# A change to a kernel

A Trainium2 kernel in Tile. Each change is traced through the code before it is run; then its result is given, and at the end why.

## The inputs

From the reference program:

~~~python
D_MODEL = 1024
BATCH = 1
SEQ = 2048
DEPTH = 1
N_MEM = 256
RMS_EPS = 1e-6
RG_HEADS = 8
RG_HEAD_DIM = 64
RG_W = RG_HEADS * RG_HEAD_DIM
CONV_WIDTH = 4
LRU_C = 8.0
DA_HEADS = 4
DA_HEAD_DIM = 64
DA_V_DIM = 2 * DA_HEAD_DIM
DA_W = DA_HEADS * DA_V_DIM
LAYER_INDEX = 1
LAMBDA_INIT = 0.8 - 0.6 * math.exp(-0.3 * (LAYER_INDEX - 1))
Q_BLOCK = 128
XA_HEADS = 4
XA_HEAD_DIM = 128
XA_W = XA_HEADS * XA_HEAD_DIM
D_MIX = RG_W + DA_W + XA_W
IN_SPLITS = [RG_W, RG_W,
             DA_HEADS * 2 * DA_HEAD_DIM, DA_HEADS * 2 * DA_HEAD_DIM,
             DA_W, DA_W,
             XA_W, XA_W]
D_IN = sum(IN_SPLITS)
kernel_name = "hymba_style_rglru_diffattn_memxattn_layer"
_first_inputs = setup_inputs
_narrow_inputs = setup_inputs
~~~

The reference program's inputs, by name, type and shape:

~~~text
x: float32 [1, 2048, 1024]
mem: float32 [1, 256, 1024]
g_pre: float32 [1024]
g_mem: float32 [1024]
w_in: float32 [1024, 4096]
w_mem_kv: float32 [1024, 1024]
conv_w: float32 [4, 512]
conv_b: float32 [512]
w_rg_a: float32 [8, 64, 64]
b_rg_a: float32 [512]
w_rg_x: float32 [8, 64, 64]
b_rg_x: float32 [512]
lru_lambda: float32 [512]
lambda_q1: float32 [64]
lambda_k1: float32 [64]
lambda_q2: float32 [64]
lambda_k2: float32 [64]
g_subln: float32 [128]
w_out: float32 [1536, 1024]
g_post: float32 [1024]
~~~

## The kernel

This version passes the check below. Parts that the changes do not touch are left out, as marked.

~~~python
import math
from contextlib import ExitStack
import concourse.bass as bass
import concourse.tile as tile
from concourse import mybir
from concourse._compat import with_exitstack
from concourse.masks import make_identity
F32 = mybir.dt.float32
F32R = mybir.dt.float32r
AF = mybir.ActivationFunctionType
ALU = mybir.AluOpType
AX = mybir.AxisListType
D = 1024
SEQ = 2048
KB = D // 128
CH = 512
NCH = SEQ // CH
NT = SEQ // 128
NMEM = 256
EPS = 1e-6
LAMBDA_INIT = 0.8 - 0.6 * math.exp(-0.3 * 0.0)
# ... lines 22 to 39 stand in the diff
    tc: tile.TileContext,
    x: bass.AP,
    mem: bass.AP,
    w_in: bass.AP,
    w_mem: bass.AP,
    w_out: bass.AP,
    w_rg: bass.AP,
    vecs: bass.AP,
    lams: bass.AP,
    g_post: bass.AP,
    out: bass.AP,
):
    nc = tc.nc
    PS = bass.MemoryType.PSUM
    const = ctx.enter_context(tc.tile_pool(name="const", bufs=1))
    tiny = ctx.enter_context(tc.tile_pool(name="tiny", bufs=3))
    big = ctx.enter_context(tc.tile_pool(name="big", bufs=6))
# ... lines 57 to 64 stand in the diff
    psO = ctx.enter_context(tc.tile_pool(name="psO", bufs=1, space=PS))
    psT = ctx.enter_context(tc.tile_pool(name="psT", bufs=2, space=PS))
    dr = ctx.enter_context(tc.tile_pool(name="dr", bufs=1, space=bass.MemoryType.DRAM))
    def f4(name, shape=(128, 1024), dt=F32, pool=p4):
        return pool.tile(list(shape), dt, tag="f4", name=name)
    def f2(name, shape=(128, 516), dt=F32, pool=p2):
        return pool.tile(list(shape), dt, tag="f2", name=name)
    def bigt(name, shape, dt=F32R):
        return big.tile(list(shape), dt, tag="big", name=name)
# ... lines 74 to 79 left out
    def ps_t(name, shape=(128, 512)):
        return psT.tile(list(shape), F32, tag="T", name=name)
    def asf(ap):
        return ap.bitcast(F32)
    QD = [[dr.tile([2, 3, 64, CH], F32, name=f"QD{h}{c}") for c in range(NCH)] for h in range(4)]
    KD = [[dr.tile([2, 2, 64, CH], F32, name=f"KD{h}{c}") for c in range(NCH)] for h in range(4)]
    VD = [[dr.tile([128, 2, 4, 128], F32, name=f"VD{h}{c}") for c in range(NCH)] for h in range(4)]
    GD = [[dr.tile([128, CH], F32, name=f"GD{h}{c}") for c in range(NCH)] for h in range(4)]
    KMD = dr.tile([4, 128, 1024], F32, name="KMD")
    YD = [[dr.tile([4, 128, 4, 128], F32, name=f"YD{g}{c}") for c in range(NCH)] for g in range(3)]
# ... lines 90 to 96 stand in the diff
    nlam = const.tile([128, 1], F32, name="nlam")
    epsb = const.tile([128, 1], F32, name="epsb")
    nsp8 = const.tile([128, 4], F32, name="nsp8")
    nsp16 = const.tile([128, 4], F32, name="nsp16")
    gsub = const.tile([128, 1], F32, name="gsub")
    tinyb = const.tile([128, 1], F32, name="tinyb")
    nbias = const.tile([128, 8], F32, name="nbias")
    carry = const.tile([128, 4], F32, name="carry")
# ... lines 105 to 112 stand in the diff
            out=cmask, in_=cmask, pattern=[[-1, 128]], compare_op=ALU.is_ge,
            fill=NEG, base=0, channel_multiplier=1)
        nc.vector.memset(epsb, EPS)
# ... lines 116 to 121 stand in the diff
        nc.vector.tensor_mul(s, lv[:, :, 0, :], lv[:, :, 1, :])
        nc.vector.tensor_reduce(out=d, in_=s, op=ALU.add, axis=AX.X)
# ... lines 124 to 130 stand in the diff
        nc.scalar.activation(z, ab, AF.Exp, scale=-1.0)
        nc.vector.tensor_scalar_add(s1, z, 2.0)
        nc.vector.reciprocal(s1, s1)
        nc.vector.tensor_mul(s1, s1, z)
        nc.vector.tensor_mul(s2, s1, s1)
        nc.vector.memset(acc, 2.0 / 15)
        for n in (13, 11, 9, 7, 5, 3, 1):
            nc.vector.tensor_mul(acc, acc, s2)
            nc.vector.tensor_scalar_add(acc, acc, 2.0 / n)
        nc.vector.tensor_mul(acc, acc, s1)
        nc.vector.tensor_scalar_max(neg, neg, 0.0)
# ... lines 142 to 149 stand in the diff
        nc.tensor.matmul(o, w, xx, start=start, stop=stop)
        now[0] += max(o.free_size(), 256) / 2400.0
    def transpose(o, i):
        nc.tensor.transpose(o, i, ident)
        now[0] += 0.109
    def spawn(gen, delay=0.0):
        streams.append([now[0] + delay, gen])
    def store(fn, delay):
        def go():
            fn()
            return
            yield
        spawn(go(), delay)
    def pump():
        busy = True
        while busy:
            busy = False
            for st in list(streams):
                if st[0] <= now[0]:
# ... lines 169 to 171 left out
                    else:
                        st[0] = now[0] + d
                    busy = True
    def drain(cond=None):
        pump()
        while streams and not (cond is not None and cond()):
            now[0] = max(now[0], min(st[0] for st in streams))
            pump()
    def split_weight(raw, hi, lo, eng=nc.gpsimd):
        nc.scalar.copy(hi, raw)
        eng.tensor_sub(lo, raw, asf(hi))
    def mm3(o, wh, wl, xh, xl, first, last):
# ... lines 184 to 241 stand in the diff
            row = [f2(name, (128, 512), pool=pe) for _ in range(2)]
            for j in range(2):
                nc.sync.dma_start(row[j], src[i * 128:(i + 1) * 128, j * 512:(j + 1) * 512])
            ts.append(row)
# ... lines 246 to 284 stand in the diff
                w = wcv[i0 + kb // 2]
                if p < 2:
                    cs = slice(half * 128, half * 128 + 128)
                    mm3(o, w[:, 0, kb % 2, cs], w[:, 1, kb % 2, cs],
                        memT[0][:, kb, :], memT[1][:, kb, :], kb == 0, kb == KB - 1)
                else:
# ... lines 291 to 296 stand in the diff
            else:
                cs = slice((p - 2) * 256, (p - 2) * 256 + 256)
                hi, lo = vmh[:, half, cs], vml[:, half, cs]
            nc.scalar.copy(hi, o)
# ... lines 301 to 308 stand in the diff
    state = {}
    def ev_qk(h, c, which, o):
        t = f4("qkhl", (128, 2, CH), F32R)
        if which == 0:
            nc.scalar.activation(t[:, 0], o, AF.Copy, scale=DA_SCALE)
            nc.vector.scalar_tensor_tensor(t[:, 1], o, DA_SCALE, asf(t[:, 0]), op0=ALU.mult, op1=ALU.subtract)
        else:
            nc.scalar.copy(t[:, 0], o)
            nc.vector.tensor_sub(t[:, 1], o, asf(t[:, 0]))
        def st():
            for k in range(2):
                rows = asf(t[k * 64:(k + 1) * 64])
                dst = (QD, KD)[which][h][c][k]
                nc.sync.dma_start(dst[0:2].rearrange("l r t -> r l t"), rows)
                if which == 0:
                    nc.sync.dma_start(dst[2], rows[:, 0, :])
        store(st, 3.0)
    def ev_v(hp, c, half, o):
        t = f4("vhl", (128, 2, 2, 2, 128), F32R)
        ov = o.rearrange("p (t h d) -> p h t d", t=2, h=2)
        for hh in range(2):
            nc.scalar.copy(t[:, 0, hh], ov[:, hh])
            nc.vector.tensor_sub(t[:, 1, hh], ov[:, hh], asf(t[:, 0, hh]))
# ... lines 332 to 335 left out
    def ev_g(hp, c, half, o):
# ... lines 337 to 343 left out
    def load_km():
        for i, n in enumerate(("kmh", "kml", "vmh", "vml")):
            t = state[n] = f4(n, (128, 4, 256) if i < 2 else (128, 2, 512), F32R)
            nc.sync.dma_start(asf(t).rearrange("p a b -> p (a b)"), KMD[i])
    def ev_xa(h, c, which, o):
        if which == 0:
            sg = f2("xag", (128, CH))
            sigmoid(sg, o)
            nc.vector.tensor_mul(sg, o, sg)
            state["xag"] = sg
            return
        sg = state.pop("xag")
        q = f4("xaq", (128, 2, CH), F32R)
        nc.scalar.copy(q[:, 0], o)
        nc.vector.tensor_sub(q[:, 1], o, asf(q[:, 0]))
        state["xa_live"] = state.get("xa_live", 0) + 1
        spawn(xa_steps(h, c, q, sg), 1.6)
    def xa_steps(h, c, q, sg):
        kmh, kml, vmh, vml = (state[n] for n in ("kmh", "kml", "vmh", "vml"))
        P = f4("xap", (128, 4, 256))
        nm = tiny.tile([128, 4], F32, tag="xam", name="xam")
        l = tiny.tile([128, 4], F32, tag="xal", name="xal")
        for j in range(2):
            s = ps_s("xas", (128, 2, 256))
            for b in range(2):
                i = 2 * j + b
# ... lines 370 to 381 stand in the diff
        yield 5.5
        o = None
        es = slice(h * 128, h * 128 + 128)
        for m in range(2):
            t = ps_t("xat")
            for i in range(4):
# ... lines 388 to 395 stand in the diff
            mm3(o, vmh[:, m, es], vml[:, m, es], hi, lo, m == 0, m == 1)
        nc.vector.tensor_mul(sg, o, sg)
        store(lambda: store_y(2, h, c, sg), 3.0)
        state["xa_live"] -= 1
    def rg_weights():
        raw = f4("rgraw", (128, 1024))
        nc.sync.dma_start(raw, w_rg)
        state["rgh"] = f4("rgh", (128, 4, 2, 128), F32R)
        state["rgl"] = f4("rgl", (128, 4, 2, 128), F32R)
        split_weight(raw, state["rgh"].rearrange("p a b c -> p (a b c)"),
                     state["rgl"].rearrange("p a b c -> p (a b c)"))
    def ev_rg(b, c, which, o):
        if which == 0:
            if c % 2:
                drain(lambda: not state["xa_live"])
            xr = f2("xr")
            if c == 0:
                nc.gpsimd.memset(xr[:, 0:3], 0.0)
            else:
                nc.gpsimd.tensor_copy(xr[:, 0:3], halo[:, b, :])
            nc.scalar.copy(xr[:, 3:515], o)
# ... lines 417 to 427 stand in the diff
            nc.gpsimd.tensor_sub(xh[:, 1], xc[:, 0:CH], asf(xh[:, 0]))
            state["xc"] = xc, xh
            return
        xc, xh = state.pop("xc")
# ... lines 432 to 437 stand in the diff
            yield 0.5
        if "rgh" not in state:
            rg_weights()
            yield 5.0
        ri = f4("ri", (128, 2, CH))
# ... lines 443 to 473 stand in the diff
            kt[h, 0] = [t[:, i, :].rearrange("p (c t) -> p c t", c=2) for i in range(2)]
            vt[h, 0] = [t[:, 2 + i, :].rearrange("p (l t e) -> p l t e", l=2, t=4) for i in range(2)]
            for i in range(2):
# ... lines 477 to 485 stand in the diff
                room["kv"] -= 1
                t = bigt("kv", (128, 4, 1024))
                if what == 0:
                    kt[h, 1] = [t[:, i, :].rearrange("p (c t) -> p c t", c=2) for i in range(4)]
                    for i in range(4):
                        keys(h, i, kt[h, 1][i])
                    kready[h, 1] = now[0] + 7.0
                else:
                    vt[h, 1] = [t[:, i, :].rearrange("p (l t e) -> p l t e", l=2, t=4) for i in range(4)]
                    for i in range(4):
                        nc.sync.dma_start(asf(vt[h, 1][i]), VD[h][i])
    def load_q2(h, qb):
        t = f2("q2", (128, 2, 2, 128), F32R)
        cs = slice((qb % 4) * 128, (qb % 4) * 128 + 128)
# ... lines 500 to 522 stand in the diff
                nk = (kend + 511) // 512
                nm = tiny.tile([128, 2, nk], F32, tag="nm", name="nm")
                l = tiny.tile([128, 2, nk], F32, tag="l", name="l")
                e = {}
                for kc in range(nk):
                    w = min(512, kend - 512 * kc)
                    while room["e"] < 2:
                        yield 0.4
                    room["e"] -= 2
                    for c in range(2):
                        e[kc, c] = f2("e", (128, 512), pool=pe)
# ... lines 534 to 576 stand in the diff
            prev = None
            def pv(kp, hi, lo):
                for k in range(2):
                    kb = 2 * kp + k
                    last = kb == 2 * pr + 1
                    cs = slice(k * 256, k * 256 + (128 if last else 256))
                    ot = o[:, 128:256] if last else o
                    v = vs[kb // 4]
                    mm3(ot, v[:, 0, kb % 4, :], v[:, 1, kb % 4, :], hi[:, cs], lo[:, cs], kb == 0, last)
            for kp in range(pr + 1):
                t = ps_t("pt")
                hl = pt_p.tile([128, 2, 512], F32R, tag="pt", name="pthl")
                hi, lo = hl[:, 0, :], hl[:, 1, :]
                n = 0
                for k in range(2):
                    kb = 2 * kp + k
                    ks = slice((kb % 4) * 128, (kb % 4) * 128 + 128)
                    for b in range(2):
# ... lines 595 to 608 stand in the diff
                room["kv"] += 1
            A = f2("oa", (128, 2, 256))
            gt = f2("gt", (128, 256))
            c, j = divmod(pr, 2)
            nc.sync.dma_start(gt, GD[h][c][:, j * 256:j * 256 + 256])
            nc.scalar.copy(A[:, 0, :], o)
            nc.gpsimd.tensor_mul(A[:, 1, :], A[:, 0, :], A[:, 0, :])
            B = f2("sq", (128, 2, 256), F32R)
            nc.scalar.copy(B[:, 0, :], A[:, 1, :])
            nc.gpsimd.tensor_sub(B[:, 1, :], A[:, 1, :], asf(B[:, 0, :]))
            nc.gpsimd.tensor_mul(A[:, 0, :], A[:, 0, :], gt)
            spawn(subln(h, pr, A, B), SS_WAIT)
            yield 0.5
    def subln(h, pr, A, B):
        c, j = divmod(pr, 2)
        s = ps_t("ss", (128, 256))
        mm(s, ones_r, B[:, 0, :], True, False)
        mm(s, ones_r, B[:, 1, :], False, True)
        r = A[:, 1, :]
        nc.scalar.activation(r, s, AF.Ln, scale=1.0 / 128, bias=epsb)
        nc.scalar.activation(r, r, AF.Exp, scale=-0.5)
        nc.vector.scalar_tensor_tensor(r, A[:, 0, :], gsub, r, op0=ALU.mult, op1=ALU.mult)
        yield 3.0
# ... lines 632 to 640 stand in the diff
            for u in range(4):
                hooks.get((p, u), lambda: None)()
                c, half = chunks[u // 2], u % 2
                while c not in ready:
                    drain(lambda: c in ready)
                o = ps_m("ip")
                hh, hl = hnT[c]
                steps = []
                for kb in range(KB):
                    w = wcv[ip + kb // 2]
                    if kind == "v":
                        for t in range(2):
                            tk = slice((2 * half + t) * 128, (2 * half + t + 1) * 128)
                            ot = o[:, t * 256:(t + 1) * 256]
                            steps.append((t, kb, ot, hh[:, kb, tk], hl[:, kb, tk], w[:, 0, kb % 2, :],
                                          w[:, 1, kb % 2, :]))
                    else:
# ... lines 658 to 700 stand in the diff
            t = [[f4("wo", (128, D), F32R, pw if kb < 3 else p4) for kb in range(4)] for _ in range(2)]
        else:
# ... lines 703 to 719 stand in the diff
    gp = [f2("gp", (128, 512)) for _ in range(2)]
    for j in range(2):
        nc.sync.dma_start(gp[j], g_post[j * 512:(j + 1) * 512].unsqueeze(0).to_broadcast([128, 512]))
    GRP = (0, 2, 1)
    def y_ready(tt, grp):
        return grp != 1 or all((h, tt // 2) in normed for h in range(4))
    def get_y(tt, grp):
        if (tt, grp) not in grans:
            drain(lambda: y_ready(tt, grp))
            grans[tt, grp] = y_granule(tt, grp)
        return grans[tt, grp]
    for tt in range(NT):
        res = f4("res")
        ss = tiny.tile([128, 2], F32, tag="oss", name="oss")
        os = [None, None]
        order = [(half, grp) for half in range(2) for grp in GRP] if tt else \
                [(half, grp) for grp in GRP for half in range(2)]
        for half, grp in order:
            cs = slice(half * 512, half * 512 + 512)
            g, wt = get_y(tt, grp), wout[grp]
            if os[half] is None:
                os[half] = ps_m("po")
            o = os[half]
            for kb in range(4):
                mm3(o, g[:, 0, kb, :], g[:, 1, kb, :], wt[0][kb][:, cs], wt[1][kb][:, cs],
# ... lines 745 to 755 left out
        xt = f4("xres")
# ... lines 757 to 759 left out
        for j in range(2):
            cs = slice(j * 512, (j + 1) * 512)
# ... lines 762 to 764 left out
def kernel(**inputs):
# ... lines 766 to 776 left out
    def cols(v, n):
# ... lines 778 to 784 left out
    vecs = _np.concatenate([
# ... lines 786 to 789 left out
    lams = _np.stack([a["lambda_q1"], a["lambda_k1"], a["lambda_q2"], a["lambda_k2"]])
# ... lines 791 to 803 left out
    for name, v in feeds:
        v = _np.ascontiguousarray(v)
        arrays[f"in_{name}_dram"] = v
        args.append(nc.dram_tensor(f"in_{name}_dram", v.shape, _mybir.dt.from_np(v.dtype),
                                   kind="ExternalInput").ap())
    args.append(nc.dram_tensor("out_0_dram", (SEQ, D), _mybir.dt.from_np(_np.dtype("float32")),
                               kind="ExternalOutput").ap())
# ... lines 811 to 815 left out
~~~

## The check

Each version is built for the chip and then run in the instruction-level simulator with its race detector on. The run must end, and the outputs must be finite and agree with the reference within bounds. A version can fail by a data race, a semaphore race, a deadlock, NaN or inf, wrong values, a read of memory that it has not written, or a refusal by the build. The simulator fills memory that was never written with NaN and refuses most reads of bytes that still belong to an earlier tile. Tile gives a tile its slot at its first write; tiles of one tag take their slots in the order in which the code first writes them, while other ready work may be reordered; a deadlock over slots is found when the kernel is built.

## Change 1, to the kernel above

~~~diff
--- before.py
+++ after.py
@@ -22,18 +22,22 @@
 XA_SCALE = 128.0 ** -0.5
 DA_SCALE = 0.125
 NEG = -1e30
-S_PACE, S_GAP, T_GAP, P_WAIT, SS_WAIT = 2.5, 1.2, 1.4, 6.5, 5.0
-N_E = 12
+S_PACE, S_GAP, T_GAP, P_WAIT, SS_WAIT, PRIO, PRS, PRX, PRN, PRM, PRW, PRR, PRC, SP2, PW2, TG2, Z0, SP3, PW3, TG3, NE, XT_GAP, SQ_GAP, X1P, X1W, SPX, PWX, TGX = 3.2, 1.2, 2.2, 6.5, 5.0, 1000, 500, 500, 0, 300, 0, -200, 0, 2.8, 6.5, 2.2, 8, 2.4, 6.5, 2.2, 12, 1.0, 1.7, 1, 12.0, 2.4, 6.5, 2.2
+N_E = int(NE)
 PAIRS = (
     [("qk", h, (8 + h, 12 + h)) for h in (0, 1)]
-    + [("v", 0, (16, 17))]
+    + [("v", 0, (16, 17)), ("g", 0, (20, 21))]
     + [("qk", h, (8 + h, 12 + h)) for h in (2, 3)]
-    + [("v", 1, (18, 19)), ("g", 0, (20, 21)), ("g", 1, (22, 23))]
+    + [("v", 1, (18, 19)), ("g", 1, (22, 23))]
     + [("xa", h, (28 + h, 24 + h)) for h in range(4)]
     + [("rg", b, (b, 4 + b)) for b in range(4)]
 )
+ORDER_A = tuple(range(16))
+ORDER_B = (0, 8, 1, 9, 2, 10, 3, 11, 4, 12, 5, 13, 6, 14, 7, 15)
+NX = 13
 MEM_PAIRS = [(0, 1), (2, 3), (4, 5), (6, 7)]
-V_GPRE, V_GMEM, V_CW, V_CB, V_BA, V_BX, V_LRU, V_SUB, V_N = 0, 8, 16, 32, 36, 40, 44, 48, 49
+V_GPRE, V_GMEM, V_CW = 0, 8, 16
+V_CB, V_BA, V_BX, V_LRU, V_SUB, V_N = 16, 20, 24, 28, 32, 49
 @with_exitstack
 def hybrid_layer(
     ctx: ExitStack,
@@ -57,8 +61,8 @@
     pe = ctx.enter_context(tc.tile_pool(name="pe", bufs=N_E))
     pw = ctx.enter_context(tc.tile_pool(name="pw", bufs=6))
     p4 = ctx.enter_context(tc.tile_pool(name="p4", bufs=7))
+    praw = ctx.enter_context(tc.tile_pool(name="praw", bufs=3))
     pt_p = ctx.enter_context(tc.tile_pool(name="pt", bufs=2))
-    praw = ctx.enter_context(tc.tile_pool(name="praw", bufs=3))
     p2 = ctx.enter_context(tc.tile_pool(name="p2", bufs=9))
     psM = ctx.enter_context(tc.tile_pool(name="psM", bufs=2, space=PS))
     psS = ctx.enter_context(tc.tile_pool(name="psS", bufs=3, space=PS))
@@ -90,7 +94,8 @@
     ident = const.tile([128, 128], F32, name="ident")
     ones_r = const.tile([128, 128], F32R, name="ones_r")
     cmask = const.tile([128, 128], F32, name="cmask")
-    vec = const.tile([128, V_N], F32, name="vec")
+    vec = const.tile([128, V_CW], F32, name="vec")
+    vec2 = const.tile([128, V_N - V_CW], F32, name="vec2")
     lam_in = f2("lam_in", (128, 4, 64))
     lam_s = f2("lam_s", (128, 2, 64))
     sp = const.tile([128, 6, 4], F32, name="sp")
@@ -105,8 +110,7 @@
     halo = const.tile([128, 4, 3], F32, name="halo")
     def setup():
         nc.scalar.preload_act_table_set("natural_log_exp_and_others")
-        nc.scalar.dma_start(vec, vecs)
-        nc.scalar.dma_start(lam_in, lams.unsqueeze(0).to_broadcast([128, 4, 64]))
+        nc.scalar.dma_start(vec, vecs[:, 0:V_CW])
         make_identity(nc, ident)
         nc.gpsimd.memset(cmask, 0.0)
         nc.gpsimd.affine_select(
@@ -116,6 +120,8 @@
         nc.vector.memset(tinyb, 1e-37)
         nc.vector.tensor_scalar(ones_r, ident, 0.0, 1.0, op0=ALU.mult, op1=ALU.add)
     def setup2():
+        nc.sync.dma_start(lam_in, lams.unsqueeze(0).to_broadcast([128, 4, 64]))
+        nc.sync.dma_start(vec2, vecs[:, V_CW:V_N])
         s = lam_s
         d = sp[:, 0, 0:2]
         lv = lam_in.rearrange("p (a b) d -> p a b d", b=2)
@@ -124,7 +130,7 @@
         nc.scalar.activation(d, d, AF.Exp)
         nc.vector.tensor_sub(nlam, d[:, 1:2], d[:, 0:1])
         nc.vector.tensor_scalar_add(nlam, nlam, -LAMBDA_INIT)
-        L = vec[:, V_LRU:V_LRU + 4]
+        L = vec2[:, V_LRU:V_LRU + 4]
         neg, ab, z, s1, s2, acc = (sp[:, i, :] for i in range(6))
         nc.vector.tensor_scalar_mul(neg, L, -1.0)
         nc.vector.tensor_max(ab, L, neg)
@@ -142,8 +148,8 @@
         nc.vector.tensor_add(acc, acc, neg)
         nc.vector.tensor_scalar_mul(nsp8, acc, -8.0)
         nc.vector.tensor_scalar_mul(nsp16, acc, -16.0)
-        nc.vector.tensor_scalar_mul(nbias, vec[:, V_BA:V_BA + 8], -1.0)
-        nc.vector.tensor_scalar_mul(gsub, vec[:, V_SUB:V_SUB + 1], 1.0 - LAMBDA_INIT)
+        nc.vector.tensor_scalar_mul(nbias, vec2[:, V_BA:V_BA + 8], -1.0)
+        nc.vector.tensor_scalar_mul(gsub, vec2[:, V_SUB:V_SUB + 1], 1.0 - LAMBDA_INIT)
     now = [0.0]
     streams = []
     def mm(o, w, xx, start, stop):
@@ -184,58 +190,69 @@
         mm(o, wh, xh, first, False)
         mm(o, wl, xh, False, False)
         mm(o, wh, xl, False, last)
-    def rsqrt_mean(r, ss, n):
+    def rsqrt_mean(r, ss, n, eng=nc.gpsimd):
         v = tiny.tile(list(r.shape), F32, tag="rsv", name="rsv")
         t = tiny.tile(list(r.shape), F32, tag="rst", name="rst")
-        nc.gpsimd.tensor_scalar(v, ss, 1.0 / n, EPS, op0=ALU.mult, op1=ALU.add)
+        eng.tensor_scalar(v, ss, 1.0 / n, EPS, op0=ALU.mult, op1=ALU.add)
         nc.scalar.activation(r, v, AF.Ln)
         nc.scalar.activation(r, r, AF.Exp, scale=-0.5)
-        nc.gpsimd.tensor_mul(t, r, r)
-        nc.gpsimd.tensor_mul(t, t, v)
-        nc.gpsimd.tensor_scalar(t, t, -0.5, 1.5, op0=ALU.mult, op1=ALU.add)
-        nc.gpsimd.tensor_mul(r, r, t)
+        eng.tensor_mul(t, r, r)
+        eng.tensor_mul(t, t, v)
+        eng.tensor_scalar(t, t, -0.5, 1.5, op0=ALU.mult, op1=ALU.add)
+        eng.tensor_mul(r, r, t)
     def sigmoid(o, z, nb=0.0):
         nc.scalar.activation(o, z, AF.Exp, scale=-1.0, bias=nb)
         nc.scalar.activation(o, o, AF.Ln, bias=1.0)
         nc.scalar.activation(o, o, AF.Exp, scale=-1.0)
-    def norm_rows(tiles):
+    def norm_rows(tiles, eng=nc.gpsimd):
+        for _ in norm_steps(tiles, eng):
+            pass
+    def norm_steps(tiles, eng=nc.gpsimd):
         n = len(tiles)
         ss = tiny.tile([128, n, 2], F32, tag="ss", name="ss")
         for i, row in enumerate(tiles):
             for j, p in enumerate(row):
                 junk = f4("junk", (128, 512))
                 nc.scalar.activation(junk, p, AF.Square, accum_out=ss[:, i, j:j + 1])
+                yield SQ_GAP
         r = tiny.tile([128, n], F32, tag="rs", name="rs")
-        nc.gpsimd.tensor_add(r, ss[:, :, 0], ss[:, :, 1])
-        rsqrt_mean(r, r, D)
-        for i, row in enumerate(tiles):
-            for p in row:
-                nc.vector.tensor_scalar_mul(p, p, r[:, i:i + 1])
+        with tc.high_priority(offset=2000):
+            eng.tensor_add(r, ss[:, :, 0], ss[:, :, 1])
+            rsqrt_mean(r, r, D, eng)
+            for i, row in enumerate(tiles):
+                for p in row:
+                    nc.vector.tensor_scalar_mul(p, p, r[:, i:i + 1])
     def transpose_norm(tiles, dst, gcol):
         n = len(tiles)
-        for kb in range(KB):
-            t = ps_t("xt", (128, n, 128))
-            for i in range(n):
-                transpose(t[:, i, :], tiles[i][kb // 4][:, (kb % 4) * 128:(kb % 4) * 128 + 128])
-            tf = t.rearrange("p a b -> p (a b)")
-            g = vec[:, gcol + kb:gcol + kb + 1]
-            nc.scalar.activation(dst[0][:, kb, :], tf, AF.Copy, scale=g)
-            nc.vector.scalar_tensor_tensor(dst[1][:, kb, :], tf, g, asf(dst[0][:, kb, :]),
-                                           op0=ALU.mult, op1=ALU.subtract)
-            yield 1.0
-    wsrc = [w_mem[i] for i in range(16)] + [w_in[i] for i in range(64)] * 2
+        per = 4 // n
+        for k0 in range(0, KB, per):
+            t = ps_t("xt", (128, per, n, 128))
+            for kb in range(k0, k0 + per):
+                for i in range(n):
+                    transpose(t[:, kb - k0, i, :], tiles[i][kb // 4][:, (kb % 4) * 128:(kb % 4) * 128 + 128])
+            with tc.high_priority(offset=2000):
+                for kb in range(k0, k0 + per):
+                    tf = t[:, kb - k0].rearrange("p a b -> p (a b)")
+                    g = vec[:, gcol + kb:gcol + kb + 1]
+                    nc.scalar.activation(dst[0][:, kb, :], tf, AF.Copy, scale=g)
+                    nc.vector.scalar_tensor_tensor(dst[1][:, kb, :], tf, g, asf(dst[0][:, kb, :]),
+                                                   op0=ALU.mult, op1=ALU.subtract)
+            yield XT_GAP
+    wsrc = [w_mem[i] for i in range(16)] + [w_in[4 * p + i] for p in ORDER_A + ORDER_B for i in range(4)]
     wraw, wcv = {}, {}
     def w_load(*ids):
         for i in ids:
             if i < len(wsrc):
                 wraw[i] = praw.tile([128, 512], F32, tag="raw", name="wraw")
                 nc.sync.dma_start(wraw[i], wsrc[i])
-    def w_conv(*ids):
+    def w_conv(*ids, eng=nc.gpsimd):
         for i in ids:
             if i < len(wsrc):
                 w = wcv[i] = f4("wp", (128, 2, 2, 256), F32R, pw)
-                split_weight(wraw.pop(i), w[:, 0].rearrange("p a b -> p (a b)"),
-                             w[:, 1].rearrange("p a b -> p (a b)"))
+                with tc.high_priority(offset=int(PRC)):
+                    split_weight(wraw.pop(i), w[:, 0].rearrange("p a b -> p (a b)"),
+                                 w[:, 1].rearrange("p a b -> p (a b)"), eng)
+                w_load(i + 3)
     def load_rows(src, n, name):
         ts = []
         for i in range(n):
@@ -246,39 +263,40 @@
         return ts
     def new_hnT(c):
         hnT[c] = [bigt(f"hnT{c}{l}", (128, KB, CH)) for l in range(2)]
-    def prep_x(c, rows):
-        norm_rows(rows)
-        yield 6.0
+    def prep_x(c, rows, wait=6.0):
+        if wait:
+            norm_rows(rows)
+            yield wait
         new_hnT(c)
         yield from transpose_norm(rows, hnT[c], V_GPRE)
         ready.add(c)
     hnT = {}
     ready = set()
+    stored = set()
     setup()
     mrows = load_rows(mem, 2, "memx")
     w_load(0, 1, 2)
     xr0 = load_rows(x, 4, "xrow")
     xb = bigt("xrows", (128, 4, 2, 512), F32)
     xr1 = [[xb[:, i, j, :] for j in range(2)] for i in range(4)]
-    for i in range(4):
-        nc.sync.dma_start(xb[:, i].rearrange("p a b -> p (a b)"), x[CH + i * 128:CH + (i + 1) * 128, :])
     mT = bigt("memT", (128, 2, KB, NMEM))
     memT = [mT[:, 0], mT[:, 1]]
-    setup2()
-    norm_rows(mrows)
+    norm_rows(mrows, nc.vector)
     for _ in transpose_norm(mrows, memT, V_GMEM):
         pass
-    w_conv(0, 1)
-    w_load(3)
-    w_conv(2, 3)
+    w_conv(0, 1, 2, 3, eng=nc.vector)
     kmh = f4("kmh", (128, 4, NMEM), F32R)
     kml = f4("kml", (128, 4, NMEM), F32R)
     vmh = f4("vmh", (128, 2, 512), F32R)
     vml = f4("vml", (128, 2, 512), F32R)
     spawn(prep_x(0, xr0))
+    store(setup2, 90.0)
     for p in range(4):
         i0 = 4 * p
-        w_load(i0 + 4, i0 + 5)
+        if p == X1P:
+            for i in range(4):
+                nc.sync.dma_start(xb[:, i].rearrange("p a b -> p (a b)"), x[CH + i * 128:CH + (i + 1) * 128, :])
+            spawn(prep_x(1, xr1, X1W))
         for half in range(2):
             o = ps_m("kv", (128, 256))
             for kb in range(KB):
@@ -291,6 +309,8 @@
                     tk = slice(half * 128, half * 128 + 128)
                     mm3(o, memT[0][:, kb, tk], memT[1][:, kb, tk], w[:, 0, kb % 2, :], w[:, 1, kb % 2, :],
                         kb == 0, kb == KB - 1)
+                if half == 1 and kb in (1, 3):
+                    w_conv(i0 + 6 + kb // 2)
                 pump()
             if p < 2:
                 hi, lo = kmh[:, 2 * p + half, :], kml[:, 2 * p + half, :]
@@ -301,8 +321,6 @@
             nc.vector.tensor_sub(lo, o, asf(hi))
             if half == 0:
                 w_conv(i0 + 4, i0 + 5)
-                w_load(i0 + 6, i0 + 7)
-        w_conv(i0 + 6, i0 + 7)
     for i, t in enumerate((kmh, kml, vmh, vml)):
         nc.sync.dma_start(KMD[i], asf(t).rearrange("p a b -> p (a b)"))
     drain()
@@ -370,12 +388,13 @@
                 ts = slice(i * 128, i * 128 + 128)
                 mm3(s[:, b, :], q[:, 0, ts], q[:, 1, ts], kmh[:, h, :], kml[:, h, :], True, True)
             js = slice(2 * j, 2 * j + 2)
-            nc.vector.tensor_reduce(out=nm[:, js], in_=s, op=ALU.max, axis=AX.X)
-            nc.vector.tensor_scalar_mul(nm[:, js], nm[:, js], -XA_SCALE)
-            for b in range(2):
-                i = 2 * j + b
-                nc.scalar.activation(P[:, i, :], s[:, b, :], AF.Exp, scale=XA_SCALE,
-                                     bias=nm[:, i:i + 1], accum_out=l[:, i:i + 1])
+            with tc.high_priority(offset=int(PRX)):
+                nc.vector.tensor_reduce(out=nm[:, js], in_=s, op=ALU.max, axis=AX.X)
+                nc.vector.tensor_scalar_mul(nm[:, js], nm[:, js], -XA_SCALE)
+                for b in range(2):
+                    i = 2 * j + b
+                    nc.scalar.activation(P[:, i, :], s[:, b, :], AF.Exp, scale=XA_SCALE,
+                                         bias=nm[:, i:i + 1], accum_out=l[:, i:i + 1])
         nc.vector.reciprocal(l, l)
         for i in range(4):
             nc.gpsimd.tensor_scalar(P[:, i, :], P[:, i, :], l[:, i:i + 1], 1.0, op0=ALU.mult, op1=ALU.mult)
@@ -388,8 +407,9 @@
                 transpose(t[:, i * 128:(i + 1) * 128], P[:, i, m * 128:(m + 1) * 128])
             hl = f4("xapt", (128, 2, CH), F32R)
             hi, lo = hl[:, 0, :], hl[:, 1, :]
-            nc.scalar.copy(hi, t)
-            nc.vector.tensor_sub(lo, t, asf(hi))
+            with tc.high_priority(offset=int(PRX)):
+                nc.scalar.copy(hi, t)
+                nc.vector.tensor_sub(lo, t, asf(hi))
             yield 2.0
             if o is None:
                 o = ps_s("xao")
@@ -417,11 +437,11 @@
             if c < NCH - 1:
                 nc.gpsimd.tensor_copy(halo[:, b, :], xr[:, 512:515])
             xc = f2("xc")
-            cw = V_CW + 4 * b
-            nc.vector.tensor_scalar(xc[:, 0:CH], xr[:, 0:CH], vec[:, cw:cw + 1], vec[:, V_CB + b:V_CB + b + 1],
+            cw = 4 * b
+            nc.vector.tensor_scalar(xc[:, 0:CH], xr[:, 0:CH], vec2[:, cw:cw + 1], vec2[:, V_CB + b:V_CB + b + 1],
                                     op0=ALU.mult, op1=ALU.add)
             for k in range(1, 4):
-                nc.vector.scalar_tensor_tensor(xc[:, 0:CH], xr[:, k:k + CH], vec[:, cw + k:cw + k + 1],
+                nc.vector.scalar_tensor_tensor(xc[:, 0:CH], xr[:, k:k + CH], vec2[:, cw + k:cw + k + 1],
                                                xc[:, 0:CH], op0=ALU.mult, op1=ALU.add)
             xh = f4("xchl", (128, 2, CH), F32R)
             nc.vector.tensor_copy(xh[:, 0], xc[:, 0:CH])
@@ -432,6 +452,7 @@
         gs = f2("rgg", (128, CH))
         sigmoid(gs, o)
         nc.vector.tensor_mul(gs, o, gs)
+        state["rg_live"] = state.get("rg_live", 0) + 1
         spawn(rg_gates(b, c, xc, xh, gs), 2.0)
     def rg_gates(b, c, xc, xh, gs):
         while state["xa_live"]:
@@ -443,31 +464,36 @@
         for g in range(2):
             o = ps_s("rgo")
             mm3(o, state["rgh"][:, b, g, :], state["rgl"][:, b, g, :], xh[:, 0], xh[:, 1], True, True)
-            sigmoid(ri[:, g, :], o, nbias[:, 4 * g + b:4 * g + b + 1])
-        r, i = ri[:, 0, :], ri[:, 1, :]
-        a = f2("rga", (128, CH))
-        nc.scalar.activation(a, r, AF.Exp, scale=nsp8[:, b:b + 1])
-        nc.scalar.activation(r, r, AF.Exp, scale=nsp16[:, b:b + 1])
-        nc.gpsimd.tensor_mul(i, i, xc[:, 0:CH])
-        nc.vector.tensor_scalar(r, r, 1.0, 1.0, op0=ALU.min, op1=ALU.subtract)
-        nc.scalar.activation(r, r, AF.Ln, scale=-1.0, bias=tinyb)
-        nc.scalar.activation(r, r, AF.Exp, scale=0.5)
-        nc.gpsimd.tensor_mul(i, i, r)
-        nc.vector.tensor_tensor_scan(r, a, i, 0.0 if c == 0 else carry[:, b:b + 1], op0=ALU.mult, op1=ALU.add)
-        if c < NCH - 1:
-            nc.gpsimd.tensor_copy(carry[:, b:b + 1], r[:, CH - 1:CH])
-        nc.vector.tensor_mul(r, r, gs)
+            with tc.high_priority(offset=int(PRX)):
+                sigmoid(ri[:, g, :], o, nbias[:, 4 * g + b:4 * g + b + 1])
+        with tc.high_priority(offset=int(PRR)):
+            r, i = ri[:, 0, :], ri[:, 1, :]
+            a = f2("rga", (128, CH))
+            nc.scalar.activation(a, r, AF.Exp, scale=nsp8[:, b:b + 1])
+            nc.scalar.activation(r, r, AF.Exp, scale=nsp16[:, b:b + 1])
+            nc.gpsimd.tensor_mul(i, i, xc[:, 0:CH])
+            nc.vector.tensor_scalar(r, r, 1.0, 1.0, op0=ALU.min, op1=ALU.subtract)
+            nc.scalar.activation(r, r, AF.Ln, scale=-1.0, bias=tinyb)
+            nc.scalar.activation(r, r, AF.Exp, scale=0.5)
+            nc.gpsimd.tensor_mul(i, i, r)
+            nc.vector.tensor_tensor_scan(r, a, i, 0.0 if c == 0 else carry[:, b:b + 1], op0=ALU.mult, op1=ALU.add)
+            if c < NCH - 1:
+                nc.gpsimd.tensor_copy(carry[:, b:b + 1], r[:, CH - 1:CH])
+            nc.vector.tensor_mul(r, r, gs)
+        state["rg_live"] -= 1
         store(lambda: store_y(0, b, c, r), 11.0)
-    room = {"kv": 2, "e": 0, "pairs": 0}
+    room = {"kv": 2, "e": 0}
     kt, vt, kready = {}, {}, {}
     probs = {}
     done = set()
     normed = set()
+    def has(kind, idx, part):
+        return (kind, idx, part) in stored
     def keys(h, c, t):
         nc.sync.dma_start(asf(t), KD[h][c].rearrange("c l r t -> (l r) c t"))
     def kv_stream():
         for h in range(4):
-            while room["kv"] < 1:
+            while room["kv"] < 1 or not has("qk", h, 0) or not has("v", h // 2, 0) or (h == 3 and "b" not in state):
                 yield 0.5
             room["kv"] -= 1
             t = bigt("kv", (128, 4, 1024))
@@ -477,9 +503,9 @@
                 keys(h, i, kt[h, 0][i])
                 nc.sync.dma_start(asf(vt[h, 0][i]), VD[h][i])
             kready[h, 0] = now[0] + 7.0
-        while room["pairs"] < 6:
-            yield 0.5
         for h in range(4):
+            while not has("qk", h, 1) or not has("v", h // 2, 1):
+                yield 0.5
             for what in range(2):
                 while room["kv"] < 1:
                     yield 0.5
@@ -500,23 +526,29 @@
         for ab in range(2):
             nc.sync.dma_start(asf(t[:, ab]), QD[h][qb // 4][:, ab:ab + 2, :, cs].rearrange("c l r t -> (l r) c t"))
         return t
+    def pace(i):
+        z = 0 if "b" not in state else 3 if state["kind"] == "out" else 1
+        return ((S_PACE, P_WAIT, T_GAP), (SP2, PW2, TG2), (SPX, PWX, TGX), (SP3, PW3, TG3))[z][i]
     def s_stream(jobs):
         q2s = {}
         def q2_load(i):
-            if i < 2 * len(jobs):
+            if i < 2 * len(jobs) and i not in q2s:
                 h, pr = jobs[i // 2]
-                q2s[i] = load_q2(h, 2 * pr + i % 2)
-        q2_load(0)
-        t0, n = now[0], 0
+                if has("qk", h, pr // 4):
+                    q2s[i] = load_q2(h, 2 * pr + i % 2)
+        due = now[0]
         for ij, (h, pr) in enumerate(jobs):
+            while 2 * ij not in q2s:
+                q2_load(2 * ij)
+                yield 0.5
             while kready.get((h, pr // 4), 1e9) > now[0]:
                 yield 0.5
-            while pr >= 4 and room["pairs"] < 8:
-                yield 0.5
+            due = max(due, now[0] - 3.0)
             ks = kt[h, pr // 4]
             P = []
             for b in range(2):
                 qb = 2 * pr + b
+                q2_load(2 * ij + b)
                 q2 = q2s.pop(2 * ij + b)
                 q2_load(2 * ij + b + 1)
                 kend = (qb + 1) * 128
@@ -534,43 +566,47 @@
                         s = ps_s("s")
                         for ab in range(2):
                             mm(s[:, 0:w], q2[:, ab, c, :], ks[kc][:, c, 0:w], ab == 0, ab == 1)
-                        if kc == nk - 1:
-                            nc.vector.tensor_add(s[:, w - 128:w], s[:, w - 128:w], cmask)
-                        nc.vector.tensor_reduce(out=nm[:, c, kc:kc + 1], in_=s[:, 0:w], op=ALU.max, axis=AX.X,
-                                                negate=True)
-                        nc.scalar.activation(e[kc, c][:, 0:w], s[:, 0:w], AF.Exp, bias=nm[:, c, kc:kc + 1],
-                                             accum_out=l[:, c, kc:kc + 1])
-                        n += 1
-                        yield max(S_GAP, t0 + n * S_PACE - now[0])
-                f = tiny.tile([128, 2, nk], F32, tag="f", name="f")
-                if nk == 1:
-                    nc.vector.reciprocal(f, l)
-                    nc.vector.tensor_mul(f[:, 1, :], f[:, 1, :], nlam)
-                else:
-                    m = tiny.tile([128, 2, 1], F32, tag="m", name="m")
-                    r = tiny.tile([128, 2, 1], F32, tag="r", name="r")
-                    nc.vector.tensor_reduce(out=m, in_=nm, op=ALU.min, axis=AX.X)
-                    nc.vector.tensor_sub(f, m.to_broadcast([128, 2, nk]), nm)
-                    nc.scalar.activation(f, f, AF.Exp)
-                    nc.vector.tensor_mul(l, l, f)
-                    nc.vector.tensor_reduce(out=r, in_=l, op=ALU.add, axis=AX.X)
-                    nc.vector.reciprocal(r, r)
-                    nc.vector.tensor_mul(r[:, 1, :], r[:, 1, :], nlam)
-                    nc.vector.tensor_mul(f, f, r.to_broadcast([128, 2, nk]))
-                for kc in range(nk):
-                    w = min(512, kend - 512 * kc)
-                    e1, e2 = (e[kc, c][:, 0:w] for c in range(2))
-                    nc.gpsimd.tensor_scalar(e2, e2, f[:, 1, kc:kc + 1], 1.0, op0=ALU.mult, op1=ALU.mult)
-                    nc.vector.scalar_tensor_tensor(e1, e1, f[:, 0, kc:kc + 1], e2, op0=ALU.mult, op1=ALU.add)
+                        with tc.high_priority(offset=int(PRS)):
+                            if kc == nk - 1:
+                                nc.vector.tensor_add(s[:, w - 128:w], s[:, w - 128:w], cmask)
+                            nc.vector.tensor_reduce(out=nm[:, c, kc:kc + 1], in_=s[:, 0:w], op=ALU.max, axis=AX.X,
+                                                    negate=True)
+                            nc.scalar.activation(e[kc, c][:, 0:w], s[:, 0:w], AF.Exp, bias=nm[:, c, kc:kc + 1],
+                                                 accum_out=l[:, c, kc:kc + 1])
+                        due += pace(0)
+                        yield max(S_GAP, due - now[0])
+                with tc.high_priority(offset=int(PRN)):
+                    f = tiny.tile([128, 2, nk], F32, tag="f", name="f")
+                    if nk == 1:
+                        nc.vector.reciprocal(f, l)
+                        nc.vector.tensor_mul(f[:, 1, :], f[:, 1, :], nlam)
+                    else:
+                        m = tiny.tile([128, 2, 1], F32, tag="m", name="m")
+                        r = tiny.tile([128, 2, 1], F32, tag="r", name="r")
+                        nc.vector.tensor_reduce(out=m, in_=nm, op=ALU.min, axis=AX.X)
+                        nc.vector.tensor_sub(f, m.to_broadcast([128, 2, nk]), nm)
+                        nc.scalar.activation(f, f, AF.Exp)
+                        nc.vector.tensor_mul(l, l, f)
+                        nc.vector.tensor_reduce(out=r, in_=l, op=ALU.add, axis=AX.X)
+                        nc.vector.reciprocal(r, r)
+                        nc.vector.tensor_mul(r[:, 1, :], r[:, 1, :], nlam)
+                        nc.vector.tensor_mul(f, f, r.to_broadcast([128, 2, nk]))
+                    for kc in range(nk):
+                        w = min(512, kend - 512 * kc)
+                        e1, e2 = (e[kc, c][:, 0:w] for c in range(2))
+                        nc.gpsimd.tensor_scalar(e2, e2, f[:, 1, kc:kc + 1], 1.0, op0=ALU.mult, op1=ALU.mult)
+                        nc.vector.scalar_tensor_tensor(e1, e1, f[:, 0, kc:kc + 1], e2, op0=ALU.mult, op1=ALU.add)
                 P.append([e[kc, 0] for kc in range(nk)])
                 room["e"] += nk
-            probs[h, pr] = now[0] + P_WAIT, P
+            probs[h, pr] = now[0] + pace(1), P
             if pr == 7:
                 room["kv"] += 1
     def t_stream(jobs):
         for h, pr in jobs:
             while (h, pr) not in probs or probs[h, pr][0] > now[0] or (h, pr // 4) not in vt:
                 yield 0.4
+            while not has("g", h // 2, pr // 4):
+                yield 0.5
             _, P = probs.pop((h, pr))
             vs = vt[h, pr // 4]
             o = ps_o("o", (128, 256))
@@ -595,14 +631,15 @@
                         if kb <= 2 * pr + b:
                             transpose(t[:, n:n + 128], P[b][kb // 4][:, ks])
                             n += 128
-                nc.scalar.copy(hi[:, 0:n], t[:, 0:n])
-                nc.vector.tensor_sub(lo[:, 0:n], t[:, 0:n], asf(hi[:, 0:n]))
+                with tc.high_priority(offset=int(PRIO)):
+                    nc.scalar.copy(hi[:, 0:n], t[:, 0:n])
+                    nc.vector.tensor_sub(lo[:, 0:n], t[:, 0:n], asf(hi[:, 0:n]))
                 if kp % 2 == 1 or kp == pr:
                     room["e"] += 2
                 if prev is not None:
                     pv(*prev)
                 prev = kp, hi, lo
-                yield T_GAP
+                yield pace(2)
             pv(*prev)
             done.add((h, pr))
             if pr in (3, 7):
@@ -632,9 +669,11 @@
         nc.sync.dma_start(YD[1][c][2 * j:2 * j + 2, :, h, :].rearrange("t p k -> p t k"),
                           r.rearrange("p (t k) -> p t k", k=128))
         normed.add((h, pr))
-    def project(chunks, i0, hooks):
-        for p, (kind, idx, cols) in enumerate(PAIRS):
+    def project(chunks, i0, order, hooks):
+        for p, (kind, idx, cols) in enumerate(PAIRS[n] for n in order):
+            state["kind"] = kind
             if kind == "xa" and idx == 0:
+                drain(lambda: not state.get("rg_live"))
                 state.pop("rgh", None)
                 load_km()
             ip = i0 + 4 * p
@@ -658,43 +697,58 @@
                         cs = slice(half * 128, half * 128 + 128)
                         steps.append((0, kb, o, w[:, 0, kb % 2, cs], w[:, 1, kb % 2, cs], hh[:, kb, :], hl[:, kb, :]))
                 steps.sort(key=lambda s: s[:2])
-                for _, kb, ot, wh, wl, xh, xl in steps:
+                for t, kb, ot, wh, wl, xh, xl in steps:
                     mm3(ot, wh, wl, xh, xl, kb == 0, kb == KB - 1)
+                    if u == 3 and kb in (1, 3) and t == (kind == "v"):
+                        w_conv(ip + 6 + kb // 2)
                     pump()
-                {"qk": ev_qk, "v": ev_v, "g": ev_g, "xa": ev_xa, "rg": ev_rg}[kind](idx, c, half, o)
-                if u == 0:
-                    w_load(ip + 4, ip + 5)
-                elif u == 1:
-                    w_conv(ip + 4)
-                    w_load(ip + 6)
-                elif u == 2:
-                    w_conv(ip + 5)
-                    w_load(ip + 7)
-            w_conv(ip + 6, ip + 7)
-            room["pairs"] += 1
+                with tc.high_priority(offset=int(PRM)):
+                    {"qk": ev_qk, "v": ev_v, "g": ev_g, "xa": ev_xa, "rg": ev_rg}[kind](idx, c, half, o)
+                if u < 2:
+                    w_conv(ip + 4 + u)
+            store(lambda k=(kind, idx, chunks[0] // 2): stored.add(k), 5.0)
     def load_x(c):
         return load_rows(x[c * CH:(c + 1) * CH, :], 4, "xrow")
-    spawn(prep_x(1, xr1))
-    xr3 = []
-    project((0, 1), 16, {
-        (2, 0): lambda: spawn(prep_x(2, load_x(2))),
-        (5, 0): lambda: xr3.extend(load_x(3)),
-        (15, 2): lambda: spawn(prep_x(3, xr3)),
-    })
     jobs = [(h, pr) for h in range(4) for pr in range(4)] + [(h, pr) for h in range(4) for pr in range(4, 8)]
     def start_attention():
         room["e"] = N_E
         spawn(kv_stream())
         spawn(s_stream(jobs))
         spawn(t_stream(jobs))
+    xn = {}
+    def next_x():
+        drain(lambda: all(job in done for job in jobs[:12]))
+        room["e"] -= 8
+        room["kv"] -= 2
+        xn[2] = load_x(2)
+        xb = bigt("xrows", (128, 4, 2, 512), F32)
+        xn[3] = [[xb[:, i, j, :] for j in range(2)] for i in range(4)]
+        for i in range(4):
+            t0 = 3 * CH + i * 128
+            nc.sync.dma_start(xb[:, i].rearrange("p a b -> p (a b)"), x[t0:t0 + 128, :])
+        for c in (2, 3):
+            spawn(norm_steps(xn[c]), 6.0 if c == 2 else 20.0)
+    def prep_next(c):
+        yield from prep_x(c, xn.pop(c), False)
+        if c == 2:
+            room["e"] += 8
+        else:
+            room["kv"] += 1
+    def start_b():
+        state["b"] = True
+        room["kv"] += 1
+        spawn(prep_next(3))
+    project((0, 1), 16, ORDER_A, {
+        (2, 0): start_attention,
+        (NX, 0): next_x,
+        (15, 2): lambda: spawn(prep_next(2)),
+    })
     wout, grans = {}, {}
     def y_granule(tt, grp):
+        g = f4("yg", (128, 2, 4, 128), F32R)
         raw = praw.tile([128, 512], F32, tag="raw", name="yraw")
         nc.sync.dma_start(raw, YD[grp][tt // 4][tt % 4])
-        g = f4("yg", (128, 2, 4, 128), F32R)
-        hi, lo = g[:, 0].rearrange("p a b -> p (a b)"), g[:, 1].rearrange("p a b -> p (a b)")
-        nc.scalar.copy(hi, raw)
-        nc.gpsimd.tensor_sub(lo, raw, asf(hi))
+        split_weight(raw, g[:, 0].rearrange("p a b -> p (a b)"), g[:, 1].rearrange("p a b -> p (a b)"))
         return g
     def load_wout(grp):
         if grp == 1:
@@ -703,17 +757,18 @@
             bt = [bigt("wout", (128, 4, D)) for _ in range(2)]
             t = [[b[:, kb, :] for kb in range(4)] for b in bt]
         for kb in range(4):
+            raw = f4("woraw")
+            nc.sync.dma_start(raw, w_out[4 * grp + kb])
             for j in range(2):
                 cs = slice(j * 512, (j + 1) * 512)
-                raw = praw.tile([128, 512], F32, tag="raw", name="woraw")
-                nc.sync.dma_start(raw, w_out[4 * grp + kb, :, cs])
-                split_weight(raw, t[0][kb][:, cs], t[1][kb][:, cs], nc.vector if j else nc.gpsimd)
+                with tc.high_priority(offset=int(PRW)):
+                    split_weight(raw[:, cs], t[0][kb][:, cs], t[1][kb][:, cs], nc.vector if j else nc.gpsimd)
         wout[grp] = t
     def last_pair():
         grans[0, 0] = y_granule(0, 0)
         load_wout(0)
-    room["pairs"] = 0
-    project((2, 3), 80, {(0, 2): start_attention, (15, 2): last_pair})
+    project((2, 3), 80, ORDER_B, {(0, 0): start_b, (15, 2): last_pair})
+    state["kind"] = "out"
     grans[0, 2] = y_granule(0, 2)
     load_wout(2)
     load_wout(1)
~~~

### Trace

1. Hunks in order.
- Constants: pacing and priority numbers; `PAIRS` reordered; `ORDER_A`, `ORDER_B`, `NX = 13`; `V_CB..V_SUB` now 16, 20, 24, 28, 32.
- `praw` opened before `pt`; bufs unchanged.
- `vec` split into `vec` (128×16) and `vec2` (128×33).
- `setup` loads `vecs[:, 0:16]`; the `lam_in` and `vec2` DMAs move into `setup2`, whose reads use `vec2`.
- `norm_steps` generator; `transpose_norm` packs `per` blocks per "T" tile; `wsrc` follows the orders; `w_conv` ends with `w_load(i + 3)` (tag "raw", 3 slots).
- Prologue: `setup2` deferred by `store(setup2, 90.0)`; `xb` load and `prep_x(1)` at p = 1.
- `xa_steps`, `rg_gates`, `s_stream`, `t_stream`: priority blocks, `rg_live`, gating by `has(...)`.
- `project` takes an order; attention starts at A (2,0); new `next_x`, `prep_next`, `start_b`.
- `y_granule`, `load_wout`: "woraw" becomes an "f4" tile from p4.

2. `vec2` offsets. Old columns were CW 16, CB 32, BA 36, BX 40, LRU 44, SUB 48. Minus 16 gives 0, 16, 20, 24, 28, 32, matching the new constants. `cw = 4 * b` reaches column 15, and `V_SUB` = 32 is below 33. The host-side `vecs` packing (lines 786 to 789) is left out.

3. Is `setup2` traced before its readers? It is spawned at `now` + 90, and the printed `drain()` after the KMD stores runs until `streams` is empty. So `setup2` and `prep_x(1)` finish tracing before `project`. `nlam`, `gsub`, `nbias`, `nsp8` and `vec2` are read only later. `rsqrt_mean` uses the immediate `EPS`, and the prologue reads only `vec[:, 0:16]`. `lam_in` and `lam_s` get their "f2" slots then, with none other in use.

4. `transpose_norm`. n = 2 gives per = 2 and shape (128, 2, 2, 128); n = 4 gives per = 1 and (128, 1, 4, 128). Both are 512 fp32, one bank. `tf` is 256 wide for `memT[:, kb, :]` and 512 for `hnT`. The `scalar_tensor_tensor` has one PSUM input. `eng=nc.vector` acts on SBUF operands only.

5. Weight chain. `w_load(0,1,2)`, then `w_conv(0..3)` loads 3..6; load 3 follows conv 0, so `wraw.pop(3)` finds it. Mem loop p = 0: conv 4, 5 after half 0, conv 6 at kb 1 and 7 at kb 3 of half 1. At p = 3 convs 16..19 run, serving `ip` = 16.
With pw at 6 slots, 0..3 plus 4, 5 fill it. Conv 6 needs slot 0, last read at kb 0..1 of half 1 and already traced. Conv 7 needs slot 1, read at kb 2..3. In `project`, "v" sorts steps by (t, kb), and `t == (kind == "v")` picks t = 1, the last reader. `len(wsrc)` = 144; B's last `ip` = 140, so convs 144+ are skipped. Raw tiles are always three ahead of their conversion, filling 3 slots exactly. By `last_pair` all are consumed, so "yraw" finds room.

6. Order against data. `wsrc` uses `w_in[4 * p + i]` for p in the order, and `project` iterates `PAIRS[n]` over the same order. This matches if the host packs `w_in` from `PAIRS`, which is in lines left out.
`ORDER_B` gives: qk0, xa0, qk1, xa1, v0, xa2, g0, xa3, qk2, rg0, qk3, rg1, v1, rg2, g1, rg3. All xa precede all rg, as `rg_gates` expects. `ev_rg` drains `xa_live` only when `c % 2`, and `rg_gates` loops on it otherwise. The new drain on `rg_live` at xa0 finishes A's gates before `rgh` is popped.

7. DRAM gating. QD/KD stores are delayed 3.0 from each eviction; `stored.add` comes 5.0 after the last eviction. So every store has an earlier due time, and is traced earlier unless both fall due in one pump, where the list order (store spawned first) still holds. The `ev_v`/`ev_g` store delays are left out. Part = `chunks[0] // 2` is 0 for A and 1 for B. Jobs pr 0..3 use qb 0..7, chunks 0..1; pr 4..7 use chunks 2..3 for Q. `gt` reads `GD[h][pr // 2]` behind `has("g", h // 2, pr // 4)`. For b = 1 the `q2_load` shares `pr`, so the pop cannot miss.

8. "big" slots (6) in phase A. `xb` takes 1, `mT` 1, hnT0 2, hnT1 2: six. hnT1's second tile is written while `xb` is read, and six slots cover it. After the prologue `xb` and `mT` are free, so 4 are held and kv = 2. h0 and h1 load (kv 0); each pr 3 finish returns one. h2 loads after v1; h3 waits for "b". After 12 jobs kv = 2 − 3 + 3 = 2.

9. `next_x` at A p = 13. Can the drain finish? qk3, v1 and g1 were stored at p = 5..7, so jobs h0..h2 complete. `done.add` and the kv return lie in one step with no printed yield between. kv becomes 0, and `xb` takes one slot (5 held).
`prep_next(2)` at (15,2): c = chunks[1] from u = 2 onward, so hnT0's reads are all traced. hnT2 takes one free slot and one of hnT0's, leaving hnT1 (2), hnT2 (2), `xb` (1) and one free slot.
`start_b`: kv = 1. hnT1 is fully read, so three are free. hnT3 takes 2 and kv h3 takes 1, giving six. After `prep_next(3)` frees `xb`, kv + 1: hnT2, hnT3 and two kv tiles. The count balances.

10. "pe" slots (12). After 12 jobs all `e` are returned, 12; minus 8 gives 4, and `load_x(2)` takes 8. `s_stream` is blocked on h3, so nothing competes. Prologue: 4 `memx` + 8 `xrow` = 12. The 8 return once `prep_next(2)` ends.

11. Are rows normalized before transposing? `norm_steps(xn[2])` starts at +6 and takes 8 × 1.7 = 13.6; chunk 3 starts at +20 and ends near +33.6. One pair is 96 matmuls × 0.213 ≈ 20.5. (15,2) lies about 51 after (13,0), so both are traced first. The two generators barely overlap, and `ss` has 3 slots.

12. Part-1 kv. For each h keys then values are allocated; keys return at `pr == 7` in `s_stream`, values in `t_stream`. With kv = 2 after h3's part 0, h0 takes both, and h1's keys follow. The tail slots for `wout` equal hnT2's and hnT3's.

13. p4 pressure (7 slots). In B, the four `kmh..vml` tiles stay live from p = 1 to p = 7. The remaining three serve `qkhl`/`vhl` (stored after 3.0), `xaq`, `xap` and `xapt`. An xa chunk holds q, then P and one `xapt`; q is dead after the scores. A `qkhl` traced before `xapt` has its store DMA traced 3.0 later on sync, possibly after PE work needing the slot. Tile may reorder that ready DMA. In A, the "junk" tiles are short-lived. At the tail: `grans` two, group-1 weights 2 in p4, `woraw` transient, `res`, `xres` and a new `yg`: about 7 to 8. The release order there depends on lines left out, so this is the tightest count.

14. Weighing. Offsets, the weight chain, big and pe accounting, and DRAM gating all close on printed lines. No certain fault was found. The possible one is a slot deadlock on "f4" or "f2" from the new interleaving (step 13). The riskiest new access is `s_stream` reading QD and `kv_stream` reading KD during the projection, closed by `has("qk", ...)` with `stored.add` at 5.0 after the 3.0 stores. The forecast is a pass.

Verdict before the run: it passes the check (chance of passing: 66 in 100).

### Result

The version passed the check.

## Why change 1 passed

A near version deadlocked:

~~~text
DeadlockException: Deadlock detected!
Tile xapt_12091 (needed by I-12092, InstTensorCopy from kernel.py::410) is waiting for a slot of tag 'f4' of pool 'p4' (bufs=7); all of that tag's slots are held by vmh_9812, vml_9814, wo_11927, wo_11931, xap_11986, yg_11898, yg_12079.
Tile kv_12496 (needed by I-12497, InstDMACopy from kernel.py::521) is waiting for a slot of tag 'big' of pool 'big' (bufs=6); all of that tag's slots are held by kv_10713, kv_12074, wout_11584, wout_11585, wout_11902, wout_11903.
If the tiles on a line above must be live at the same time, raise bufs= for their tag or give some of them another tag.
  line 865, in kernel: with _tile.TileContext(nc) as tc:
~~~

From that version to this one (the hunks that bear on the fault; 14 others are left out):

~~~diff
--- before.py
+++ after.py
@@ -33,5 +33,6 @@
     + [("rg", b, (b, 4 + b)) for b in range(4)]
 )
-ORDER_B = (0, 12, 1, 2, 13, 3, 4, 14, 5, 6, 15, 7, 8, 9, 10, 11)
+ORDER_A = tuple(range(16))
+ORDER_B = (0, 8, 1, 9, 2, 10, 3, 11, 4, 12, 5, 13, 6, 14, 7, 15)
 NX = 13
 MEM_PAIRS = [(0, 1), (2, 3), (4, 5), (6, 7)]
~~~

The place where the near version broke is tag "f4" of `p4` (bufs=7) at the tail. The rule comes from the check and the message: a tile waiting on a tag whose slots are all held by tiles that cannot be released first is a build-time deadlock.

In `PAIRS`, indices 8 to 11 are the "xa" pairs. The near version's `ORDER_B` ends `8, 9, 10, 11`, so the last `xa_steps` ran into the output stage. The message lists seven holders: `vmh`, `vml`, `xap`, two `wo` and two `yg`. `xapt_12091` needed an eighth slot. `xap` is read for both `m` trips, and `vmh`/`vml` are read by the `mm3` that consumes `xapt`. The two `wo` tiles (kb = 3, in `p4`) serve every `tt`. The message does not show why the two `yg` stayed held. The `kv_12496` wait on "big" is likely a consequence.

Here `ORDER_B = (0, 8, 1, 9, 2, 10, 3, 11, 4, 12, ...)` puts "xa" at positions 1, 3, 5 and 7. At position 9, `ev_rg` runs `drain(lambda: not state["xa_live"])` for c = 3. Every reader of `vmh`, `vml` and `xap` is therefore traced before `last_pair`. The kernel before the change had the same protection, since `PAIRS` ended with "rg". Changing `ORDER_B` alone is not run, nor is a chip run.

The trace in hindsight. Steps 6 and 13 came nearest: step 6 unrolled `ORDER_B`, and step 13 ended `kmh..vml` at p = 7. Neither tied that to the tail. Step 13's end is also one pair early: `ev_xa` spawns the last `xa_steps` after u = 3 of p = 7, so `vmh` and `vml` are still read in p = 8. Step 14 did name a slot deadlock on "f4" or "f2" as the possible fault, but it ranked the QD/KD reads the riskiest access, while the near version broke on "f4".

Step 13 is incomplete in the list behind "about 7 to 8". Its own list sums to 8 and omits `rgh`, `rgl`, `xchl` and `ri` of rg3, the last pair, making 12 names. The step left the count open on left-out lines.

Steps 2, 6 and 7 rested on unprinted lines: the `vecs` and `w_in` packing and the `ev_v`/`ev_g` delays. The pass settles those and the "f4"/"f2" slot doubt for this build.

To carry over. When a change reorders the pairs of `project`, take the last pair's still-live tiles of each shared tag and add them to those the output stage allocates. Of these, compare the ones that must be live at the same time with `bufs`, and find the drain that ends the long-lived tiles first.
